# Buffer tags of the output projection's final-norm pass in a five-group hybrid short-conv and RWKV-7 kernel

A Trainium2 kernel in Tile, reviewed for correctness before it was run.

## The reference

~~~python
import math
import jax, jax.numpy as jnp
from jax import lax
import numpy as np
D_MODEL = 1024
BATCH = 1
SEQ = 2048
DEPTH = 1
DEC_BATCH = 8
DEC_SEQ = 8
PAST_LEN = 16384
PAGE_SIZE = 128
MIX_W = D_MODEL
CONV_W = MIX_W // 2
RWKV_W = MIX_W - CONV_W
HEAD_DIM = 64
N_HEADS_RWKV = RWKV_W // HEAD_DIM
N_CONV_GROUPS = CONV_W // HEAD_DIM
CONV_K = 3
DECAY_LORA = 64
A_LORA = 64
CONV_COLS = 4 * CONV_W
RWKV_COLS = 4 * RWKV_W + DECAY_LORA + A_LORA
IN_COLS = CONV_COLS + RWKV_COLS
RMS_EPS = 1e-6
GN_EPS = 64e-5
DECAY_SCALE = math.exp(-0.5)
kernel_name = "hybrid_shortconv_rwkv7_decode_step"
def rms_norm(x, g):
    xf = x.astype(jnp.float32)
    y = xf * lax.rsqrt(jnp.mean(xf * xf, axis=-1, keepdims=True) + RMS_EPS)
    return (y * g.astype(jnp.float32)).astype(x.dtype)
def wkv7_scan(r, w, k, v, kk, a, s0):
    def step(S, inp):
        r_t, w_t, k_t, v_t, kk_t, a_t = inp
        sa = jnp.einsum('bhij,bhj->bhi', S, -kk_t)
        S = (S * w_t[:, :, None, :] + sa[..., :, None] * (kk_t * a_t)[..., None, :]
             + v_t[..., :, None] * k_t[..., None, :])
        o = jnp.einsum('bhij,bhj->bhi', S, r_t)
        return S, o
    xs = tuple(jnp.swapaxes(t, 0, 1) for t in (r, w, k, v, kk, a))
    s_fin, o = lax.scan(step, s0, xs)
    return jnp.swapaxes(o, 0, 1), s_fin
def mixer_layer(x, conv_buf, shift_prev, wkv0, norm_g, w_in, mu_shift, conv_w, w_dec2, w0,
                w_a2, a0, k_k, k_a, r_k, lnx_g, lnx_b, w_out):
    bsz, T, _ = x.shape
    xn = rms_norm(x, norm_g)
    p = xn @ w_in
    pc, pr = p[..., :CONV_COLS], p[..., CONV_COLS:]
    h = pc[..., 0:CONV_W]
    bg = pc[..., CONV_W:2 * CONV_W]
    cg = pc[..., 2 * CONV_W:3 * CONV_W]
    gc = pc[..., 3 * CONV_W:]
    u = cg * h
    u_ext = jnp.concatenate([conv_buf.astype(u.dtype), u], axis=1)
    z = (conv_w[0] * u_ext[:, 0:T] + conv_w[1] * u_ext[:, 1:T + 1]
         + conv_w[2] * u_ext[:, 2:T + 2])
    y_conv = bg * z * jax.nn.silu(gc)
    new_conv = u_ext[:, -(CONV_K - 1):]
    pr_first = shift_prev.astype(xn.dtype) @ w_in[:, CONV_COLS:]
    pr_prev = jnp.concatenate([pr_first[:, None], pr[:, :-1]], axis=1)
    pr = pr + mu_shift * (pr_prev - pr)
    new_shift = xn[:, -1]
    o0 = 3 * RWKV_W
    r = pr[..., 0:RWKV_W]
    k = pr[..., RWKV_W:2 * RWKV_W]
    v = pr[..., 2 * RWKV_W:o0]
    wl = pr[..., o0:o0 + DECAY_LORA]
    al = pr[..., o0 + DECAY_LORA:o0 + DECAY_LORA + A_LORA]
    gr = pr[..., o0 + DECAY_LORA + A_LORA:]
    f32 = jnp.float32
    decay = jnp.exp(-DECAY_SCALE * jax.nn.sigmoid((w0 + jnp.tanh(wl) @ w_dec2).astype(f32)))
    a = jax.nn.sigmoid((a0 + al @ w_a2).astype(f32))
    hs = (bsz, T, N_HEADS_RWKV, HEAD_DIM)
    rf = r.astype(f32).reshape(hs)
    kf = k.astype(f32)
    vf = v.astype(f32).reshape(hs)
    kk = (kf * k_k.astype(f32)).reshape(hs)
    kk = kk / jnp.maximum(jnp.sqrt(jnp.sum(kk * kk, axis=-1, keepdims=True)), 1e-12)
    kf = (kf * (1.0 + (a - 1.0) * k_a.astype(f32))).reshape(hs)
    af = a.reshape(hs)
    wf = decay.reshape(hs)
    o, s_fin = wkv7_scan(rf, wf, kf, vf, kk, af, wkv0.astype(f32))
    mean = jnp.mean(o, axis=-1, keepdims=True)
    var = jnp.mean(jnp.square(o - mean), axis=-1, keepdims=True)
    on = ((o - mean) * lax.rsqrt(var + GN_EPS)).reshape(bsz, T, RWKV_W)
    on = on * lnx_g.astype(f32) + lnx_b.astype(f32)
    bonus = jnp.sum(rf * kf * r_k.astype(f32), axis=-1, keepdims=True) * vf
    y_rwkv = (on + bonus.reshape(bsz, T, RWKV_W)).astype(x.dtype) * jax.nn.silu(gr)
    y = jnp.concatenate([y_conv, y_rwkv], axis=-1) @ w_out
    return x + y, new_conv, new_shift, s_fin.astype(wkv0.dtype)
def setup_inputs(seed: int = 0) -> dict:
    key = jax.random.key(seed)
    ks = jax.random.split(key, 24)
    f = jnp.float32
    nrm = lambda i, shape, s: jax.random.normal(ks[i], shape, f) * s
    return {
        "x_prompt": nrm(0, (BATCH, SEQ, D_MODEL), 1.0),
        "x_sample": nrm(1, (DEC_BATCH, DEC_SEQ, D_MODEL), 1.0),
        "state_conv": nrm(2, (DEPTH, DEC_BATCH, CONV_K - 1, CONV_W), 1.0),
        "state_shift": nrm(3, (DEPTH, DEC_BATCH, D_MODEL), 1.0),
        "state_wkv": nrm(4, (DEPTH, DEC_BATCH, N_HEADS_RWKV, HEAD_DIM, HEAD_DIM), 0.5),
        "norm_g": 1.0 + nrm(5, (DEPTH, D_MODEL), 0.02),
        "w_in": nrm(6, (DEPTH, D_MODEL, IN_COLS), D_MODEL ** -0.5),
        "mu_shift": jax.random.uniform(ks[7], (DEPTH, RWKV_COLS), f, 0.0, 1.0),
        "conv_w": nrm(8, (DEPTH, CONV_K, CONV_W), CONV_K ** -0.5),
        "w_dec2": nrm(9, (DEPTH, DECAY_LORA, RWKV_W), 0.1),
        "w0": nrm(10, (DEPTH, RWKV_W), 0.5) + 1.0,
        "w_a2": nrm(11, (DEPTH, A_LORA, RWKV_W), 0.1),
        "a0": nrm(12, (DEPTH, RWKV_W), 0.1),
        "k_k": 0.85 + nrm(13, (DEPTH, RWKV_W), 0.05),
        "k_a": 1.0 + nrm(14, (DEPTH, RWKV_W), 0.05),
        "r_k": nrm(15, (DEPTH, N_HEADS_RWKV, HEAD_DIM), 0.1),
        "lnx_g": 1.0 + nrm(16, (DEPTH, RWKV_W), 0.02),
        "lnx_b": nrm(17, (DEPTH, RWKV_W), 0.02),
        "w_out": nrm(18, (DEPTH, MIX_W, D_MODEL), MIX_W ** -0.5),
        "final_norm_g": 1.0 + nrm(19, (D_MODEL,), 0.02),
    }
def reference(x_prompt, x_sample, state_conv, state_shift, state_wkv, norm_g, w_in, mu_shift,
              conv_w, w_dec2, w0, w_a2, a0, k_k, k_a, r_k, lnx_g, lnx_b, w_out, final_norm_g):
    dt = x_prompt.dtype
    hp, hs = x_prompt, x_sample
    conv_p, shift_p, wkv_p, conv_s, shift_s, wkv_s = [], [], [], [], [], []
    for l in range(DEPTH):
        params = (norm_g[l], w_in[l], mu_shift[l], conv_w[l], w_dec2[l], w0[l], w_a2[l], a0[l],
                  k_k[l], k_a[l], r_k[l], lnx_g[l], lnx_b[l], w_out[l])
        hp, cp, sp, wp = mixer_layer(
            hp, jnp.zeros((BATCH, CONV_K - 1, CONV_W), dt), jnp.zeros((BATCH, D_MODEL), dt),
            jnp.zeros((BATCH, N_HEADS_RWKV, HEAD_DIM, HEAD_DIM), state_wkv.dtype), *params)
        hs, cs, ss, ws = mixer_layer(hs, state_conv[l], state_shift[l], state_wkv[l], *params)
        conv_p.append(cp); shift_p.append(sp); wkv_p.append(wp)
        conv_s.append(cs); shift_s.append(ss); wkv_s.append(ws)
    y_prompt = rms_norm(hp, final_norm_g)
    y_sample = rms_norm(hs, final_norm_g)
    return (y_prompt, y_sample, jnp.stack(conv_p), jnp.stack(shift_p), jnp.stack(wkv_p),
            jnp.stack(conv_s), jnp.stack(shift_s), jnp.stack(wkv_s))
_first_inputs = setup_inputs
def setup_inputs(seed=0):
    import zlib
    import numpy as np
    out = dict(_first_inputs(seed))
    spreads = {}
    factors = {}
    for name, (base, spread) in spreads.items():
        noise = np.random.default_rng([zlib.crc32(name.encode()), seed]).standard_normal(out[name].shape)
        drawn = base * np.exp(spread * noise) if base else spread * noise
        out[name] = __import__('jax').numpy.asarray(drawn.astype(out[name].dtype))
    for name, factor in factors.items():
        out[name] = (out[name] * factor).astype(out[name].dtype)
    return out
_narrow_inputs = setup_inputs
def setup_inputs(seed=0):
    out = dict(_narrow_inputs(seed))
    wider = {'k_k': 6.25, 'lnx_g': 10.43, 'lnx_b': 11.02, 'final_norm_g': 3.19}
    for name, times in wider.items():
        mean = out[name].mean()
        out[name] = (mean + times * (out[name] - mean)).astype(out[name].dtype)
    return out
_drawn_inputs = setup_inputs
def setup_inputs(seed=0):
    import zlib
    import numpy as np
    out = dict(_drawn_inputs(seed))
    spreads = {}
    factors = {}
    for name, (base, spread) in spreads.items():
        noise = np.random.default_rng([zlib.crc32(name.encode()), seed]).standard_normal(out[name].shape)
        drawn = base * np.exp(spread * noise) if base else spread * noise
        out[name] = __import__('jax').numpy.asarray(drawn.astype(out[name].dtype))
    for name, factor in factors.items():
        out[name] = (out[name] * factor).astype(out[name].dtype)
    return out
~~~

## The kernel before

This version deadlocked:

~~~text
DeadlockException: Deadlock detected!
Tile so_1776_9536 (needed by I-9537, InstMemset from kernel.py::734) is waiting for a slot of tag 'so' of pool 'small' (bufs=1); all of that tag's slots are held by so_1230_6359.
Tile xr_1274_6575 (needed by I-6576, InstDMACopy from kernel.py::195) is waiting for a slot of tag 'xr' of pool 'tmp' (bufs=2); all of that tag's slots are held by xr_1222_6321, xr_1256_6487.
Tile W_1328_6852 (needed by I-6853, InstMemset from kernel.py::373) is waiting for a slot of tag 'W' of pool 'tmp' (bufs=1); all of that tag's slots are held by W_1162_5950.
Tile u_1483_7811 (needed by I-7842, InstActivation from kernel.py::103) is waiting for a slot of tag 'u' of pool 'tmp' (bufs=2); all of that tag's slots are held by u_1209_6264, u_1367_7152.
Tile xi_1528_8114 (needed by I-8115, InstTensorCopy from kernel.py::502) is waiting for a slot of tag 'xi' of pool 'pair' (bufs=1); all of that tag's slots are held by xi_1380_7235.
Tile ox_1237_6395 (needed by I-6396, InstDMACopy from kernel.py::753) is waiting for a slot of tag 'ox' of pool 'tmp' (bufs=2); all of that tag's slots are held by ox_1235_6385, ox_1236_6390.
Tile Q_1146_5862 (needed by I-5970, InstTensorScalarPtr from kernel.py::406) is waiting for a slot of tag 'Q' of pool 'small' (bufs=2); all of that tag's slots are held by Q_1004_5031, Q_856_4194.
[cut]
~~~

~~~python
import math
from contextlib import ExitStack
import concourse.bass as bass
import concourse.tile as tile
from concourse import mybir
from concourse._compat import with_exitstack
F32 = mybir.dt.float32
F32R = mybir.dt.float32r
BF16 = mybir.dt.bfloat16
I32 = mybir.dt.int32
AF = mybir.ActivationFunctionType
ALU = mybir.AluOpType
PSUM = bass.MemoryType.PSUM
DRAM = bass.MemoryType.DRAM
D = 1024
CW = 512
HD = 64
KT = D // 128
SEQ = 2048
NB, NS = 8, 8
SAMP = NB * NS
NPAIR = 4
CH = 64
NG = 5
G0, GN = 256, 448
NC = 7
CONV_COLS = 4 * CW
NIN = 33
DS = math.exp(-0.5)
RMS_EPS = 1e-6
GN_EPS = 64e-5
MAGIC = float(0x5F3759DF)
TW = 452
C_ID, C_BONES, C_ONES, C_HSEL, C_X0 = 0, 128, 256, 384, 386
NCONST = 642
C_MASK, C_SMASK, C_SCM, C_SCS, C_BM = 0, 192, 384, 832, 896
NMASK = 904
P_MU, P_KK, P_KA, P_RK, P_LG, P_LB, P_W0, P_A0, P_CW, P_FG = 0, 17, 21, 25, 29, 33, 37, 41, 45, 57
NPRM = 65
def constants():
    import numpy as np
    c = np.zeros((128, NCONST), np.float32)
    m = np.zeros((128, NMASK), np.float32)
    p = np.arange(128)
    s = p % 64
    t = np.arange(64)
    c[:, C_ID:C_ID + 128] = p[:, None] == p[None, :]
    c[:, C_BONES:C_BONES + 128] = (p[:, None] // 64) == (p[None, :] // 64)
    c[:, C_ONES:C_ONES + 128] = 1.0
    c[:, C_HSEL] = p < 64
    c[:, C_HSEL + 1] = p >= 64
    j = np.arange(8)
    c[:, C_X0:C_X0 + 256] = (np.arange(32)[None, None, :] == j[None, :, None] * 4 + p[:, None, None] // 32).reshape(
        128, 256)
    strict = (s[:, None] < t[None, :])
    incl = (s[:, None] <= t[None, :])
    same = (s[:, None] // 8 == t[None, :] // 8)
    for i, w in enumerate((strict, incl, strict)):
        m[:, C_MASK + i * 64:C_MASK + i * 64 + 64] = w
        m[:, C_SMASK + i * 64:C_SMASK + i * 64 + 64] = w & same
    m[:, C_SCM:C_SCM + GN] = (np.arange(GN) % 64 != 0)[None, :]
    m[:, C_SCS:C_SCS + 64] = (t % 8 != 0)[None, :]
    m[:, C_BM:C_BM + 8] = (s[:, None] // 8) == np.arange(8)[None, :]
    return c, m
class Group:
    def __init__(self, q):
        self.q, self.samp = q, q == 0
        self.np = G0 if self.samp else GN
        self.c0 = 74 if self.samp else 0
        self.cols = self.c0 + self.np
        self.o = SAMP if self.samp else 0
        self.nt = self.np + self.o
        self.tok = 0 if self.samp else G0 + (q - 1) * GN
        self.nch = self.np // CH
        self.e = 1 if self.samp else 0
        self.n = self.nch + self.e
@with_exitstack
def trunk_kernel(ctx, tc, I, O):
    nc = tc.nc
    act, dve, pe, pool, sync = nc.scalar, nc.vector, nc.tensor, nc.gpsimd, nc.sync
    pools = {}
    for nm in ("const", "xn", "w", "pair", "tmp", "small", "ch"):
        pools[nm] = ctx.enter_context(tc.tile_pool(name=nm, bufs=1))
    psum = ctx.enter_context(tc.tile_pool(name="psum", bufs=1, space=PSUM))
    dram = ctx.enter_context(tc.tile_pool(name="dram", bufs=1, space=DRAM))
    cnt = [0]
    def T(pool, shape, tag, bufs=1, dt=F32):
        cnt[0] += 1
        return pools[pool].tile(shape, dt, tag=tag, bufs=bufs, name=f"{tag}_{cnt[0]}")
    def DT(shape, tag, bufs=1):
        cnt[0] += 1
        return dram.tile(shape, F32, tag=tag, bufs=bufs, name=f"{tag}_{cnt[0]}")
    def PS(shape, tag, bufs):
        cnt[0] += 1
        return psum.tile(shape, F32, tag=tag, bufs=bufs, name=f"{tag}_{cnt[0]}")
    def AX(shape):
        return PS(shape, "ax", 2)
    def CX(shape):
        return PS(shape, "cx", 1)
    def tmp():
        return T("tmp", [128, TW], "t", 4)
    def copy(out, in_, scale=1.0, bias=0.0):
        act.activation(out=out, in_=in_, func=AF.Copy, scale=scale, bias=bias)
    def stt(out, in0, scalar, in1, op0=ALU.mult, op1=ALU.mult, eng=dve):
        eng.scalar_tensor_tensor(out=out, in0=in0, scalar=scalar, in1=in1, op0=op0, op1=op1)
    def tt(out, in0, in1, op):
        dve.tensor_tensor(out=out, in0=in0, in1=in1, op=op)
    def mul(out, in0, in1):
        tt(out, in0, in1, ALU.mult)
    def heads():
        return ((0, slice(0, 64)), (1, slice(64, 128)))
    def other(h):
        return slice(64 - 64 * h, 128 - 64 * h)
    def mm(out, lhsT, rhs, start=True, stop=True):
        pe.matmul(out, lhsT=lhsT, rhs=rhs, start=start, stop=stop)
    groups = [Group(q) for q in range(NG)]
    yd = [DT([D, g.nt], f"yd{g.q}") for g in groups]
    xo = [DT([D, g.nt], f"xo{g.q}") for g in groups]
    wsp = [DT([2, 128, KT, 128], f"wsp{i}") for i in range(NIN + 8)]
    wdsp = [DT([2, 128, 256], f"wdsp{i}") for i in range(NPAIR)]
    cst = T("const", [128, NCONST], "cst")
    warm = T("small", [128, 1], "ss", 2)
    pool.memset(warm, 0.0)
    act.activation(out=warm, in_=warm, func=AF.Square)
    ident = cst[:, C_ID:C_ID + 128]
    bones = cst[:, C_BONES:C_BONES + 128]
    ones = cst[:, C_ONES:C_ONES + 128]
    hsel = cst[:, C_HSEL:C_HSEL + 2]
    x0 = cst[:, C_X0:C_X0 + 256]
    msk = T("const", [128, NMASK], "msk", 1, BF16)
    bmask = msk[:, C_BM:C_BM + 8]
    grow = T("const", [128, D], "grow")
    prm = T("const", [128, NPRM], "prm")
    stc = T("const", [128, 4, 16], "stc")
    def load_params():
        act.dma_start(out=cst[:, 128:], in_=I["consts"][:, 128:])
        act.dma_start(out=prm, in_=I["params"])
        act.dma_start(out=stc, in_=I["state_conv"])
    def load_masks():
        for q in range(2):
            m = slice(q * NMASK // 2, (q + 1) * NMASK // 2)
            t = tmp()[:, :NMASK // 2]
            act.dma_start(out=t, in_=I["masks"][:, m])
            pool.tensor_copy(out=msk[:, m], in_=t)
    def pcol(base, i):
        return prm[:, base + i:base + i + 1]
    omm = T("const", [128, 17], "omm")
    nkk = T("const", [128, 4], "nkk")
    hwa = T("const", [128, 8], "hwa")
    hka = T("const", [128, 4], "hka")
    c0 = T("const", [128, 4], "c0")
    carry = T("const", [128, 17], "carry")
    ucarry = T("const", [128, 4, 2], "ucarry")
    pool.memset(ucarry, 0.0)
    def derive():
        dve.tensor_scalar(out=omm, in0=prm[:, P_MU:P_MU + 17], scalar1=-1.0, scalar2=1.0, op0=ALU.mult, op1=ALU.add)
        dve.tensor_scalar(out=nkk, in0=prm[:, P_KK:P_KK + 4], scalar1=-1.0, scalar2=None, op0=ALU.mult)
        dve.tensor_scalar(out=hwa, in0=prm[:, P_W0:P_W0 + 8], scalar1=0.5, scalar2=None, op0=ALU.mult)
        dve.tensor_scalar(out=hka, in0=prm[:, P_KA:P_KA + 4], scalar1=0.5, scalar2=None, op0=ALU.mult)
        dve.tensor_scalar(out=c0, in0=hka, scalar1=-1.0, scalar2=1.0, op0=ALU.mult, op1=ALU.add)
    sst = []
    for p in range(NPAIR):
        t = T("const", [128, 64], f"sst{p}")
        pool.memset(t, 0.0)
        sst.append(t)
    def rsqrt(x, n, rows=128, tag="x"):
        w = {"g": NC, "x": 4}[tag]
        y = T("small", [128, w], "nwy" + tag, 2)[:rows, :n]
        a = T("small", [128, w], "nwa" + tag, 2)[:rows, :n]
        dve.tensor_scalar(out=a.bitcast(I32), in0=x.bitcast(I32), scalar1=1, scalar2=None,
                          op0=ALU.logical_shift_right)
        dve.tensor_scalar(out=y.bitcast(I32), in0=a.bitcast(I32), scalar1=-1.0, scalar2=MAGIC,
                          op0=ALU.mult, op1=ALU.add)
        for _ in range(3):
            mul(a, y, y)
            stt(a, a, -0.5, x)
            stt(y, a, 1.5, y, ALU.add, ALU.mult)
        return y
    def split(hi, lo, src, eng=dve):
        copy(hi, src)
        eng.tensor_tensor(out=lo, in0=src, in1=hi.bitcast(F32), op=ALU.subtract)
    XB = [[T("xn", [128, KT, GN], f"x{n}{i}", 1, F32R) for n in "hl"] for i in range(2)]
    def xprep(G):
        h, l = (t[:, :, 0:G.cols] for t in XB[G.q % 2])
        rows = []
        if G.samp:
            act.dma_start(out=ident, in_=I["consts"][:, 0:128])
            sr = T("small", [128, 144], "sub", 1)[:, :KT * NB].rearrange("p (k b) -> p k b", k=KT)
            rows.append((I["x_sample"], SAMP, None))
        for i in range(0, G.np, 128):
            n = min(128, G.np - i)
            rows.append((I["x_prompt"][G.tok + i:G.tok + i + n, :], n, G.c0 + i))
        for i, (src, n, o) in enumerate(rows):
            xt = T("tmp", [128, D], "xr", 2)[:n]
            sync.dma_start(out=xt, in_=src)
            if G.samp and i == 0:
                sync.dma_start(out=grow, in_=I["norm_g"].partition_broadcast(128).rearrange("p a d -> p (a d)"))
                act.dma_start(out=sr, in_=I["state_shift"])
                load_params()
            ss = T("small", [128, 1], "ss", 2)[:n]
            junk = T("ch", [128, KT, 64], "c2", 4)[:n].bitcast(BF16)
            act.activation(out=junk, in_=xt.rearrange("p (k c) -> p k c", k=KT), func=AF.Square, accum_out=ss)
            dve.tensor_scalar(out=ss, in0=ss, scalar1=1.0 / D, scalar2=RMS_EPS, op0=ALU.mult, op1=ALU.add)
            r = rsqrt(ss, 1, n)
            stt(xt, xt, r, grow[:n])
            if o is None:
                pool.memset(h[:, :, 72:74].bitcast(F32), 0.0)
                pool.memset(l[:, :, 72:74].bitcast(F32), 0.0)
                hv = h[:, :, 0:72].rearrange("p k (b j) -> p k b j", j=9)
                lv = l[:, :, 0:72].rearrange("p k (b j) -> p k b j", j=9)
                split(hv[:, :, :, 0], lv[:, :, :, 0], sr)
                pool.dma_start(out=O["shift_s"], in_=xt[7:SAMP:8, :])
                ps = AX([128, KT, SAMP])
                for k in range(KT):
                    pe.transpose(out=ps[:, k, :], in_=xt[:, k * 128:(k + 1) * 128], identity=ident[:SAMP, :SAMP])
                split(hv[:, :, :, 1:9], lv[:, :, :, 1:9], ps.rearrange("p k (b j) -> p k b j", j=8))
                continue
            for a in range(2):
                ps = AX([128, 4, n])
                for k in range(4):
                    kk = a * 4 + k
                    pe.transpose(out=ps[:, k, :], in_=xt[:, kk * 128:(kk + 1) * 128], identity=ident[:n, :n])
                split(h[:, a * 4:a * 4 + 4, o:o + n], l[:, a * 4:a * 4 + 4, o:o + n], ps)
            if G.q == NG - 1 and i == len(rows) - 1:
                act.dma_start(out=O["shift_p"], in_=xt[n - 1:n, :])
            yield
    def load_w(i, first):
        wh = T("w", [128, KT, 128], "wh", 3, F32R)
        wl = T("w", [128, KT, 128], "wl", 3, F32R)
        if not first:
            pool.dma_start(out=wh, in_=wsp[i][0])
            pool.dma_start(out=wl, in_=wsp[i][1])
            return wh, wl
        for k in (slice(0, 4), slice(4, 8)):
            raw = T("w", [128, 4, 128], "wr", 2)
            sync.dma_start(out=raw, in_=I["w_io"][i][:, k, :])
            split(wh[:, k, :], wl[:, k, :], raw, pool)
        sync.dma_start(out=wsp[i][0], in_=wh.bitcast(F32))
        sync.dma_start(out=wsp[i][1], in_=wl.bitcast(F32))
        return wh, wl
    def product(i, first, xh, xl):
        wh, wl = load_w(i, first)
        ps = PS([128, xh.shape[-1]], "pj", 2)
        for k in range(KT):
            mm(ps, wh[:, k, :], xh[:, k, :], start=(k == 0), stop=False)
            mm(ps, wh[:, k, :], xl[:, k, :], start=False, stop=False)
            mm(ps, wl[:, k, :], xh[:, k, :], start=False, stop=(k == KT - 1))
        return ps
    def project(G, col):
        return product(col // 128, G.q == 0, *(t[:, :, 0:G.cols] for t in XB[G.q % 2]))
    def s9(ap):
        return ap[:, 0:72].rearrange("p (b j) -> p b j", j=9)
    def s8(ap):
        return ap[:, 0:64].rearrange("p (b j) -> p b j", j=8)
    def conv_group(G, g):
        n = G.np
        u = T("tmp", [128, TW], "u", 2)
        z = T("tmp", [128, GN], "z", 2)
        sp = 80 if G.samp else 0
        us = u[:, 0:80].rearrange("p (b j) -> p b j", j=10)
        up = u[:, sp:sp + 2 + n]
        zp = z[:, G.o:G.o + n]
        ps = project(G, g * 128)
        if G.samp:
            copy(us[:, :, 2:10], s9(ps)[:, :, 1:9])
            copy(us[:, :, 0:2], stc[:, g, :].rearrange("p (b j) -> p b j", j=2))
        copy(up[:, 0:2], ucarry[:, g, :])
        copy(up[:, 2:], ps[:, G.c0:G.cols])
        yield
        ps = project(G, 2 * CW + g * 128)
        if G.samp:
            mul(us[:, :, 2:10], us[:, :, 2:10], s9(ps)[:, :, 1:9])
            zs = s8(z)
            copy(zs, us[:, :, 0:8], scale=pcol(P_CW, g))
            stt(zs, us[:, :, 1:9], pcol(P_CW, 4 + g), zs, ALU.mult, ALU.add)
            stt(zs, us[:, :, 2:10], pcol(P_CW, 8 + g), zs, ALU.mult, ALU.add)
            cs = T("small", [128, 8, 2], "csv")
            copy(cs, us[:, :, 8:10])
            act.dma_start(out=O["conv_s"][:, g, :], in_=cs.rearrange("p b j -> p (b j)"))
        mul(up[:, 2:], up[:, 2:], ps[:, G.c0:G.cols])
        copy(ucarry[:, g, :], up[:, n:n + 2])
        copy(zp, up[:, 0:n], scale=pcol(P_CW, g))
        for j in (1, 2):
            t = tmp()[:, 0:n]
            copy(t, up[:, j:j + n], scale=pcol(P_CW, 4 * j + g))
            pool.tensor_tensor(out=zp, in0=zp, in1=t, op=ALU.add)
        if G.q == NG - 1:
            act.dma_start(out=O["conv_p"][:, g, :], in_=ucarry[:, g, :])
        yield
        def each(fn):
            if G.samp:
                fn(s8(z), lambda ps: s9(ps)[:, :, 1:9], lambda t: s8(t))
            fn(zp, lambda ps: ps[:, G.c0:G.cols], lambda t: t[:, 0:n])
        ps = project(G, CW + g * 128)
        each(lambda zz, f, _: mul(zz, zz, f(ps)))
        yield
        ps = project(G, 3 * CW + g * 128)
        def one(zz, f, ft):
            t = ft(tmp())
            act.activation(out=t, in_=f(ps), func=AF.Tanh, scale=0.5)
            stt(t, t, 1.0, f(ps), ALU.add, ALU.mult)
            mul(zz, zz, t)
        each(one)
        sync.dma_start(out=yd[G.q][g * 128:(g + 1) * 128, :], in_=z[:, 0:G.nt])
        yield
    def shifted(G, i, ps, out):
        mb = tmp()
        if not G.samp:
            copy(mb[:, 0:1], carry[:, i:i + 1])
        n = G.cols
        copy(mb[:, 1:1 + n], ps, scale=pcol(P_MU, i))
        copy(carry[:, i:i + 1], mb[:, n:n + 1])
        om = omm[:, i:i + 1]
        if G.samp:
            stt(s8(out), s9(ps)[:, :, 1:9], om, s9(mb[:, 1:])[:, :, 0:8], ALU.mult, ALU.add)
        stt(out[:, G.o:G.nt], ps[:, G.c0:n], om, mb[:, G.c0:n], ALU.mult, ALU.add)
    LP = [[T("pair", [128, NC, 128], f"L{h}{i}") for h in range(2)] for i in range(2)]
    GP = [[T("pair", [128, NC, 128], f"G{h}{i}") for h in range(2)] for i in range(2)]
    ABP = [T("pair", [128, NC + 1, 64], f"AB{i}") for i in range(2)]
    XD = [T("pair", [128, 128], f"xd{i}") for i in range(2)]
    NA = T("pair", [128, 32, 32], "na")
    def clear_blocks():
        pool.memset(NA, 0.0)
        for i in range(2):
            pool.memset(ABP[i], 0.0)
            for h, hs in heads():
                pool.memset(GP[i][h][other(h), :, other(h)], 0.0)
        for t in XD:
            pool.memset(t, 0.0)
    class Pair:
        def __init__(self, G, p):
            self.G, self.p = G, p
            i = (G.q * NPAIR + p) % 2
            self.L, self.Gm, self.AB = LP[i], GP[i], ABP[i]
            self.v, self.sg, self.bv = (T("pair", [128, GN], t, 2) for t in ("v", "sg", "bv"))
            self.Q = T("small", [128, NC], "Q", 2)
            self.wc = T("small", [128, NC], "wc", 2)
            self.wcs = T("small", [128, 8], "wcs", 2) if G.samp else None
    def lora_tiles(G):
        la = [T("pair", [128, GN], f"la{i}", 1, F32R) for i in range(2)]
        t = tmp()[:, :G.nt]
        shifted(G, 12, project(G, CONV_COLS + 3 * CW), t)
        act.activation(out=t[0:64], in_=t[0:64], func=AF.Tanh)
        for i, hs in heads():
            hi, lo = la[i][hs, :G.nt], la[i][64 - 64 * i:128 - 64 * i, :G.nt]
            copy(hi, t[hs])
            dve.tensor_tensor(out=lo, in0=t[hs], in1=hi.bitcast(F32), op=ALU.subtract)
        return la
    def rwkv_pair(S, la):
        G, p = S.G, S.p
        nt, L, AB, Gm = G.nt, S.L, S.AB, S.Gm
        kb, rr = (T("tmp", [128, GN], "kr", 2)[:, :nt] for _ in range(2))
        wdh, wdl = (T("pair", [128, 256], n, 1, F32R) for n in ("wdh", "wdl"))
        if G.q == 0:
            ws = tmp()[:, 0:256]
            sync.dma_start(out=ws, in_=I["w_da"][p])
            split(wdh, wdl, ws, pool)
            sync.dma_start(out=wdsp[p][0], in_=wdh.bitcast(F32))
            sync.dma_start(out=wdsp[p][1], in_=wdl.bitcast(F32))
        else:
            pool.dma_start(out=wdh, in_=wdsp[p][0])
            pool.dma_start(out=wdl, in_=wdsp[p][1])
        shifted(G, 4 + p, project(G, CONV_COLS + CW + p * 128), kb)
        yield
        pd, pa = AX([128, nt]), AX([128, nt])
        for ps, cs, l in ((pd, slice(0, 128), la[0]), (pa, slice(128, 256), la[1])):
            mm(ps, wdh[:, cs], l[:, :nt], start=True, stop=False)
            mm(ps, wdl[:, cs], l[:, :nt], start=False, stop=True)
        w = T("tmp", [128, NC * 65], "W", 1)
        wo = 72 if G.samp else 0
        wp = w[:, wo:wo + G.nch * 65].rearrange("p (c j) -> p c j", j=65)
        wsv = w[:, 0:72].rearrange("p (b j) -> p b j", j=9)
        pool.memset(wp[:, :, 0:1], 1.0)
        if G.samp:
            pool.memset(wsv[:, :, 0:1], 1.0)
        parts = [(0, SAMP, slice(0, 1), wsv, 8)] if G.samp else []
        parts.append((G.o, G.np, slice(G.e, G.n), wp, 64))
        sq, td, ta = (T("tmp", [128, GN], n, 1)[:, :nt] for n in ("sq", "td", "ta"))
        cc, cum = sq, td
        act.activation(out=sq, in_=kb, func=AF.Square, scale=pcol(P_KK, p))
        np_ = (G.nch + 1) // 2
        pq = AX([128, 5, 2])
        for j in range(np_):
            a = G.o + j * 128
            b = min(128, nt - a)
            mm(pq[0:b, j, :], sq[:, a:a + b], hsel)
        if G.samp:
            mm(pq[0:64, 4, :], sq[:, 0:64], hsel)
        act.activation(out=td, in_=pd, func=AF.Tanh, scale=0.5, bias=hwa[:, p:p + 1])
        copy(td, td, scale=0.5, bias=0.5)
        act.activation(out=ta, in_=pa, func=AF.Tanh, scale=0.5, bias=hwa[:, 4 + p:5 + p])
        act.activation(out=cc, in_=ta, func=AF.Identity, scale=hka[:, p:p + 1], bias=c0[:, p:p + 1])
        copy(ta, ta, scale=0.5, bias=0.5)
        for o, n, chs, Wv, j in parts:
            m = msk[:, C_SCS:C_SCS + n] if j == 8 else msk[:, C_SCM:C_SCM + n]
            dve.tensor_tensor_scan(out=cum[:, o:o + n], data0=m, data1=td[:, o:o + n], initial=0.0,
                                   op0=ALU.mult, op1=ALU.add)
            act.activation(out=Wv[:, :, 1:j + 1], in_=cum[:, o:o + n].rearrange("p (c j) -> p c j", j=j),
                           func=AF.Exp, scale=-DS)
            copy(S.wcs if j == 8 else S.wc[:, 0:G.nch], Wv[:, :, j])
        wi = cum
        act.activation(out=wi, in_=cum, func=AF.Exp, scale=DS)
        for h, hs in heads():
            for par in range(2):
                m = (G.nch + 1 - par) // 2
                dve.tensor_scalar(out=S.Q[hs, G.e + par:G.n:2], in0=pq[par * 64:par * 64 + 64, 0:m, h],
                                  scalar1=1e-24, scalar2=None, op0=ALU.max)
            if G.samp:
                dve.tensor_scalar(out=S.Q[hs, 0:1], in0=pq[0:64, 4, h:h + 1], scalar1=1e-24, scalar2=None,
                                  op0=ALU.max)
        dve.reciprocal(out=S.Q[:, 0:G.n], in_=S.Q[:, 0:G.n])
        bk = T("pair", [128, NC, 2, 64], "bk", 1)
        stt(ta, kb, pcol(P_KK, p), ta)
        for o, n, chs, Wv, j in parts:
            lo = L[0][:, chs, 0:64]
            if j == 8:
                lo = lo.rearrange("p c (b j) -> p (c b) j", j=8)
            stt(lo, kb[:, o:o + n].rearrange("p (c j) -> p c j", j=j), nkk[:, p:p + 1], Wv[:, :, 0:j])
        for h, hs in heads():
            pool.tensor_tensor(out=bk[hs, 0:G.n, h, :], in0=ta[hs].rearrange("p (c j) -> p c j", j=64),
                               in1=wi[hs].rearrange("p (c j) -> p c j", j=64), op=ALU.mult)
        mul(kb, kb, cc)
        for h, hs in heads():
            mul(bk[hs, 0:G.n, 1 - h, :], kb[hs].rearrange("p (c j) -> p c j", j=64),
                wi[hs].rearrange("p (c j) -> p c j", j=64))
        shifted(G, p, project(G, CONV_COLS + p * 128), rr)
        yield
        for o, n, chs, Wv, j in parts:
            lo = L[0][:, chs, 64:128]
            if j == 8:
                lo = lo.rearrange("p c (b j) -> p (c b) j", j=8)
            mul(lo, rr[:, o:o + n].rearrange("p (c j) -> p c j", j=j), Wv[:, :, 1:j + 1])
            copy(L[1][64:128, chs, 64:128], L[0][64:128, chs, 0:64])
            copy(L[1][64:128, chs, 0:64], L[0][64:128, chs, 64:128])
        stt(rr, rr, pcol(P_RK, p), kb)
        def amat(ca, n, smask=False):
            c0_ = C_SMASK if smask else C_MASK
            pas = [AX([128, n, 128]) for h in range(2)]
            for i in range(n):
                for h, hs in heads():
                    mm(pas[h][:, i, :], bk[hs, ca + i].rearrange("p a t -> p (a t)"), L[h][hs, ca + i, :])
            def m(rows, o, w):
                return msk[rows, c0_ + o:c0_ + o + w].unsqueeze(1).to_broadcast([64, n, w])
            cs = slice(ca, ca + n)
            for h, hs in heads():
                mul(AB[hs, cs, :], pas[h][hs, :, hs], m(hs, 0, 64))
            pool.tensor_tensor(out=AB[:, cs, :], in0=AB[:, cs, :],
                               in1=S.Q[:, cs].unsqueeze(2).to_broadcast([128, n, 64]), op=ALU.mult)
            for h, hs in heads():
                mul(L[h][other(h), cs, :], pas[h][other(h)], m(other(h), 64 * h, 128))
                mul(Gm[h][hs, cs, other(h)], pas[h][hs, :, other(h)], m(hs, 64, 64))
        def tokens(ca, n):
            pb = CX([128, n, 128])
            for i in range(n):
                pe.transpose(out=pb[:, i, :], in_=bk[:, ca + i].rearrange("p a t -> p (a t)"), identity=ident)
            for h, hs in heads():
                copy(Gm[h][:, ca:ca + n, hs], pb[:, :, hs])
        spans = [(0, 1, True)] if G.samp else []
        spans += [(G.e + a, min(4, G.nch - a), False) for a in range(0, G.nch, 4)]
        for s in spans:
            amat(*s)
        store_blocks(S)
        for s in spans:
            tokens(*s[:2])
        pb = AX([128, nt])
        mm(pb, bones, rr)
        copy(S.bv[:, :nt], pb)
        shifted(G, 8 + p, project(G, CONV_COLS + 2 * CW + p * 128), S.v)
        yield
        pool.tensor_tensor(out=S.bv[:, :nt], in0=S.bv[:, :nt], in1=S.v[:, :nt], op=ALU.mult)
        g = T("tmp", [128, GN], "kr", 2)[:, :nt]
        shifted(G, 13 + p, project(G, CONV_COLS + 3 * CW + 128 + p * 128), g)
        t = tmp()[:, :nt]
        act.activation(out=t, in_=g, func=AF.Tanh, scale=0.5)
        stt(S.sg[:, :nt], t, 1.0, g, ALU.add, ALU.mult)
        yield
    def subst(na, x, n, par):
        rows = na.shape[0]
        cw = x.shape[1]
        for s in range(n - 1):
            w = min(s // par + 1, cw)
            m = n - 1 - s
            t = T("small", [128, 144], "sub", 1)[:rows, :w * m].rearrange("p (c t) -> p c t", t=m)
            mul(t, x[:, 0:w, s:s + 1].to_broadcast([rows, w, m]),
                na[:, s, s + 1:n].unsqueeze(1).to_broadcast([rows, w, m]))
            tt(x[:, 0:w, s + 1:n], x[:, 0:w, s + 1:n], t, ALU.add)
            if s % 4 == 3:
                yield
    def store_blocks(S):
        G = S.G
        S.dn = DT([2, 2, G.nch, 32, 32], f"dn{G.nch}", 2)
        for h in range(2):
            for b in range(2):
                r = h * 64 + b * 32
                sync.dma_start(out=S.dn[h, b].rearrange("c s t -> s c t"),
                               in_=S.AB[r:r + 32, G.e:G.n, b * 32:b * 32 + 32])
    def inverse(S):
        G = S.G
        e, nch, U, AB = G.e, G.nch, 4 * G.nch, S.AB
        na = NA
        x = T("pair", [128, 8, 32], "xi", 1)
        pool.tensor_copy(out=x.rearrange("p c t -> p (c t)"), in_=x0)
        for q in range(4):
            sync.dma_start(out=na[q * 32:q * 32 + U], in_=S.dn.rearrange("h b c s t -> (h b c) s t"))
        if G.samp:
            ab = AB[:, 0, :]
            dd = T("small", [128, 8], "dd", 1)
            dve.tensor_reduce(out=dd, in_=ab.rearrange("p (b t) -> p t b", t=8), axis=mybir.AxisListType.X, op=ALU.add)
            nas = T("small", [16, 8, 8], "nas", 1)
            sync.dma_start(out=nas, in_=dd)
            xs_ = T("small", [16, 8, 8], "xis", 1)
            pool.memset(xs_, 0.0)
            pool.memset(xs_.rearrange("p c t -> p (c t)")[:, 0::9], 1.0)
            yield from subst(nas, xs_, 8, 1)
            d2 = T("small", [128, 8], "dd", 1)
            sync.dma_start(out=d2, in_=xs_)
            mul(ab.rearrange("p (b t) -> p b t", t=8), d2.unsqueeze(1).to_broadcast([128, 8, 8]),
                bmask.unsqueeze(2).to_broadcast([128, 8, 8]))
        yield
        yield from subst(na, x, 32, 4)
        dx = DT([2, 2, nch, 8, 4, 32], f"dx{nch}", 2)
        for q in range(4):
            sync.dma_start(out=dx[:, :, :, :, q, :].rearrange("h b c s t -> (h b c) s t"), in_=x[q * 32:q * 32 + U])
        for h in range(2):
            for b in range(2):
                r = h * 64 + b * 32
                sync.dma_start(out=AB[r:r + 32, e:e + nch, b * 32:b * 32 + 32],
                               in_=dx[h, b].rearrange("c s q t -> (s q) c t"))
        yield
        ty = T("pair", [128, 2, NC, 32], "ty", 1)
        t1, ys = ty[:, 0, 0:nch], ty[:, 1, 0:nch]
        dve.transpose(out=t1, in_=AB[:, e:e + nch, 0:32])
        py = CX([128, nch, 32])
        for c in range(nch):
            for h in range(2):
                a, b = h * 64, h * 64 + 32
                mm(py[b:b + 32, c, :], AB[a:a + 32, e + c, 32:64], t1[a:a + 32, c, :])
        copy(ys[32:64], py[32:64])
        dve.tensor_copy(out=ys[96:128], in_=py[96:128])
        yield
        pt = CX([128, nch, 32])
        for c in range(nch):
            for h in range(2):
                a, b = h * 64, h * 64 + 32
                mm(pt[a:a + 32, c, :], ys[b:b + 32, c, :], AB[b:b + 32, e + c, 32:64])
        copy(AB[0:32, e:e + nch, 32:64], pt[0:32])
        dve.tensor_copy(out=AB[64:96, e:e + nch, 32:64], in_=pt[64:96])
    def group_tiles(S, ca, n):
        sv = T("ch", [128, 4, 2, 64], "sv", 2)
        o = ca * 64
        m = (n + 1) // 2
        pv = CX([128, m, 128])
        for i in range(m):
            w = min(128, n * 64 - i * 128)
            pe.transpose(out=pv[0:w, i, :], in_=S.v[:, o + i * 128:o + i * 128 + w], identity=ident)
        svv = sv.rearrange("p (i r) h v -> p i r h v", r=2)
        for par in range(2):
            rows = slice(par * 64, par * 64 + 64)
            k = (n + 1 - par) // 2
            if k:
                copy(svv[64:128, 0:k, par, 0, :], pv[rows, 0:k, 0:64])
                copy(svv[0:64, 0:k, par, 1, :], pv[rows, 0:k, 64:128])
        return sv
    def chain_banks():
        return [PS([128, 2, 4, 64], f"ch{h}", 1) for h in range(2)] + [PS([128, 4, 128], "cu", 1)]
    def chunk(S, c, wc, sv, i, nxt, pc, sample=None):
        for h, hs in heads():
            mm(pc[h][:, 0, i, :], S.L[h][:, c, :], sv[:, i, h, :])
        xd = XD[i % 2]
        if sample is None:
            tS = T("ch", [128, 64], "tS", 2)
            for h, hs in heads():
                copy(tS[hs], sv[hs, i, h, :], scale=S.wc[hs, wc:wc + 1])
            dve.tensor_copy(out=xd[0:64, 0:64], in_=pc[0][0:64, 0, i, :])
            copy(xd[64:128, 64:128], pc[1][64:128, 0, i, :])
        else:
            for h, hs in heads():
                tt(xd[hs, hs], pc[h][hs, 0, i, :], sample[hs], ALU.add)
        pu = pc[2][:, i, :]
        mm(pu, S.AB[:, c:c + 2, :].rearrange("p c t -> p (c t)"), xd)
        dve.tensor_scalar(out=sv[0:64, i, 0, :], in0=pu[0:64, 0:64], scalar1=S.Q[0:64, c:c + 1], scalar2=None,
                          op0=ALU.mult)
        copy(sv[64:128, i, 1, :], pu[0:64, 64:128], scale=S.Q[64:128, c:c + 1])
        for h, hs in heads():
            mm(pc[h][:, 1, i, :], S.Gm[h][:, c, :], sv[:, i, h, :])
        if sample is None:
            for h, hs in heads():
                stt(nxt(h)[hs], pc[h][hs, 1, i, :], S.wc[hs, wc:wc + 1], tS[hs], ALU.mult, ALU.add)
    def wkv(S):
        G, p = S.G, S.p
        ob = T("ch", [128, 8, 64], "c2", 4)
        if G.samp:
            sample_chunk(S, ob)
            yield
        spans = [(G.e + a, min(4, G.nch - a)) for a in range(0, G.nch, 4)]
        sv = group_tiles(S, *spans[0])
        for h, hs in heads():
            pool.tensor_copy(out=sv[hs, 0, h, :], in_=sst[p][hs])
        for gi, (ca, n) in enumerate(spans):
            nsv = sv
            pc = chain_banks()
            for i in range(n):
                if i < n - 1:
                    nxt = lambda h, t=sv, j=i + 1: t[:, j, h, :]
                elif gi == len(spans) - 1:
                    nxt = lambda h: sst[p]
                else:
                    nsv = group_tiles(S, *spans[gi + 1])
                    nxt = lambda h, t=nsv: t[:, 0, h, :]
                chunk(S, ca + i, ca + i - G.e, sv, i, nxt, pc)
                if i < n - 1:
                    yield
            for h, hs in heads():
                os_ = other(h)
                o_ = ob[os_, ca:ca + n, :]
                copy(o_, pc[h][os_, 0, 0:n, :])
                tt(o_, pc[h][os_, 1, 0:n, :], o_, ALU.add)
            sv = nsv
            yield
        if G.q == NG - 1:
            sync.dma_start(out=O["wkv_p"][p], in_=sst[p])
        gn_out(S, ob)
        yield
    def sample_chunk(S, ob):
        p = S.p
        s0 = T("ch", [128, 8, 64], "c2", 4)
        act.dma_start(out=s0, in_=I["state_wkv"][p])
        sv = group_tiles(S, 0, 1)
        pool.memset(sv[0:64, 0, 0, :], 0.0)
        pool.memset(sv[64:128, 0, 1, :], 0.0)
        pp_ = CX([128, 8, 2, 8])
        for b in range(8):
            for h, hs in heads():
                mm(pp_[hs, b], s0[hs, b, :], S.L[h][hs, 0, :].rearrange("p (a t) -> p a t", a=2)[:, :, b * 8:b * 8 + 8])
        pts = T("ch", [128, 8, 64], "c2", 4)[:, :2]
        for a in range(2):
            for h, hs in heads():
                copy(pts[hs, a, :].rearrange("p (b j) -> p b j", j=8), pp_[hs, :, a ^ h, :])
        pt = CX([128, 128])
        pe.transpose(out=pt, in_=pts.rearrange("p a t -> p (a t)"), identity=ident)
        xo_ = T("ch", [128, 8, 64], "c2", 4)[:, :2]
        for h, hs in heads():
            copy(xo_[hs, 0, :], pt[0:64, hs])
            copy(xo_[other(h), 1, :], pt[64:128, hs])
        pc = chain_banks()
        chunk(S, 0, None, sv, 0, None, pc, sample=xo_[:, 0, :])
        for h, hs in heads():
            os_ = other(h)
            tt(xo_[os_, 1, :], pc[h][os_, 0, 0, :], xo_[os_, 1, :], ALU.add)
            tt(ob[os_, 0, :], pc[h][os_, 1, 0, :], xo_[os_, 1, :], ALU.add)
        zm = T("ch", [128, 8, 64], "c2", 4)
        pm = CX([128, 8, 64])
        for h, hs in heads():
            mul(zm, sv[:, 0, h, :].unsqueeze(1).to_broadcast([128, 8, 64]),
                bmask.unsqueeze(2).to_broadcast([128, 8, 64]))
            mm(pm[hs], S.Gm[h][:, 0, hs], zm)
            if h == 0:
                zm = T("ch", [128, 8, 64], "c2", 4)
        tt(s0, pm, s0, ALU.add)
        mul(s0, s0, S.wcs.unsqueeze(2).to_broadcast([128, 8, 64]))
        sync.dma_start(out=O["wkv_s"][p], in_=s0)
    def gn_out(S, ob):
        G, p = S.G, S.p
        e, n = G.e, G.n
        st = T("small", [128, NC, 6], "st", 1)[:, :n]
        for i in range(n):
            dve.bn_stats(out=st[:, i, :], in_=ob[:, i, :])
        a = T("small", [128, NC], "ga", 1)[:, :n]
        m = T("small", [128, NC], "gm", 1)[:, :n]
        v = T("small", [128, NC], "gv", 1)[:, :n]
        tt(a, st[:, :, 1], st[:, :, 4], ALU.subtract)
        mul(a, a, a)
        tt(m, st[:, :, 1], st[:, :, 4], ALU.add)
        tt(v, st[:, :, 2], st[:, :, 5], ALU.add)
        stt(v, a, 16.0, v, ALU.mult, ALU.add)
        dve.tensor_scalar(out=v, in0=v, scalar1=1.0 / 64, scalar2=GN_EPS, op0=ALU.mult, op1=ALU.add)
        r = rsqrt(v, n, 128, "g")
        stt(m, m, -0.5, r)
        for i in range(n):
            act.activation(out=ob[:, i, :], in_=ob[:, i, :], func=AF.Identity, scale=r[:, i:i + 1],
                           bias=m[:, i:i + 1])
        yo = T("ch", [128, 8 * 64], "c2", 4)[:, :n * 64]
        m2 = (G.nch + 1) // 2
        pt = CX([128, m2, 128])
        for i in range(m2):
            w = min(128, (G.nch - 2 * i) * 64)
            pe.transpose(out=pt[0:w, i, :], in_=ob[:, e + 2 * i:e + 2 * i + w // 64, :].rearrange("p c v -> p (c v)"),
                         identity=ident)
        for par in range(2):
            k = (G.nch + 1 - par) // 2
            for h, hs in heads():
                def ev(ap):
                    return ap[hs].rearrange("p (c t) -> p c t", t=64)[:, e + par:n:2, :]
                stt(ev(yo), pt[par * 64:par * 64 + 64, 0:k, other(h)], pcol(P_LG, p)[hs], ev(S.bv[:, :n * 64]),
                    ALU.mult, ALU.add)
        if e:
            pt = CX([64, 128])
            pe.transpose(out=pt, in_=ob[:, 0, :], identity=ident)
            for h, hs in heads():
                stt(yo[hs, 0:64], pt[:, other(h)], pcol(P_LG, p)[hs], S.bv[hs, 0:64], ALU.mult, ALU.add)
        stt(yo, yo, pcol(P_LB, p), S.sg[:, :n * 64], ALU.add, ALU.mult)
        sync.dma_start(out=yd[G.q][CW + p * 128:CW + (p + 1) * 128, :], in_=yo)
    def out_group(G):
        nt = G.nt
        yh, yl = (t[:, :, 0:nt] for t in XB[G.q % 2])
        for k in range(KT):
            raw = tmp()[:, :nt]
            sync.dma_start(out=raw, in_=yd[G.q][k * 128:(k + 1) * 128, :])
            copy(yh[:, k, :], raw, scale=0.5)
            stt(yl[:, k, :], raw, 0.5, yh[:, k, :].bitcast(F32), ALU.mult, ALU.subtract)
        acc = T("tmp", [128, GN], "acc", 1)[:, :nt]
        for m in range(8):
            f = slice(m * 128, (m + 1) * 128)
            xt = T("tmp", [128, GN], "ox", 2)[:, :nt]
            if G.samp:
                sync.dma_start(out=xt[:, 0:SAMP], in_=I["xs_t"][f, :])
            sync.dma_start(out=xt[:, G.o:nt], in_=I["xp_t"][f, G.tok:G.tok + G.np])
            ps = product(NIN + m, G.q == 0, yh, yl)
            tt(xt, ps, xt, ALU.add)
            if m == 0:
                act.activation(out=acc, in_=xt, func=AF.Square)
            else:
                t = tmp()[:, :nt]
                act.activation(out=t, in_=xt, func=AF.Square)
                pool.tensor_tensor(out=acc, in0=acc, in1=t, op=ALU.add)
            sync.dma_start(out=xo[G.q][f, :], in_=xt)
            yield
        nf, w = nt // 128, nt % 128
        pr = AX([128, 4])
        for i in range(nf + (w > 0)):
            b = min(128, nt - i * 128)
            mm(pr[0:b, i:i + 1], acc[:, i * 128:i * 128 + b], ones[:, 0:1])
        s = T("small", [128, 4], "so", 1)
        pool.memset(s, 1.0)
        for rows, cs in ((128, slice(0, nf)), (w, slice(nf, nf + 1))):
            if rows:
                dve.tensor_scalar(out=s[0:rows, cs], in0=pr[0:rows, cs], scalar1=1.0 / D, scalar2=RMS_EPS,
                                  op0=ALU.mult, op1=ALU.add)
        r = rsqrt(s, 4)
        dg = tmp()[:, :nt]
        pR = AX([128, nt])
        for i in range(nf + (w > 0)):
            b = min(128, nt - i * 128)
            c = slice(i * 128, i * 128 + b)
            copy(dg[0:b, c], ident[0:b, 0:b], scale=r[0:b, i:i + 1])
            mm(pR[:, c], ones[0:b, :], dg[0:b, c])
        R = acc
        copy(R, pR)
        yield
        for m in range(8):
            f = slice(m * 128, (m + 1) * 128)
            t = T("tmp", [128, GN], "ox", 2)[:, :nt]
            sync.dma_start(out=t, in_=xo[G.q][f, :])
            stt(t, t, pcol(P_FG, m), R)
            if G.samp:
                act.dma_start(out=O["y_s"][f, :], in_=t[:, 0:SAMP])
            act.dma_start(out=O["y_p"][f, G.tok:G.tok + G.np], in_=t[:, G.o:nt])
            if m % 4 == 3:
                yield
    tasks = []
    def advance(n):
        for _ in range(n):
            while tasks:
                try:
                    next(tasks[0])
                    break
                except StopIteration:
                    tasks.pop(0)
    def chain(S):
        yield from inverse(S)
        yield
        yield from wkv(S)
    def run(gen, n):
        for _ in gen:
            advance(n)
    clear_blocks()
    run(xprep(groups[0]), 0)
    derive()
    load_masks()
    out = iter(())
    pre = iter(())
    for G in groups:
        la = lora_tiles(G)
        for p in range(NPAIR):
            S = Pair(G, p)
            run(rwkv_pair(S, la), 2)
            tasks.append(chain(S))
            if p == 1 and G.q:
                out = out_group(groups[G.q - 1])
            if p == (1 if G.q == 0 else 3) and G.q < NG - 1:
                pre = xprep(groups[G.q + 1])
            for _ in conv_group(G, p):
                advance(2)
                next(pre, None)
                for _ in range(1 if p < 3 else 4):
                    next(out, None)
    while tasks:
        advance(1)
    run(out, 0)
    run(out_group(groups[-1]), 0)
_OUTS = [("y_p", (D, SEQ)), ("y_s", (D, SAMP)), ("conv_p", (128, 4, 2)), ("shift_p", (1, D)),
         ("wkv_p", (NPAIR, 128, HD)), ("conv_s", (128, 4, 16)), ("shift_s", (NB, D)),
         ("wkv_s", (NPAIR, 128, NB, HD))]
def layout(inputs):
    import numpy as np
    def cols(name):
        return np.asarray(inputs[name]).reshape(-1, 128).T
    def tiles(name):
        return np.asarray(inputs[name]).reshape(KT, 128, -1, 128).transpose(2, 1, 0, 3)
    a = {n: np.asarray(inputs[n]) for n in inputs}
    r = {
        "consts": constants()[0],
        "masks": constants()[1],
        "params": np.concatenate([cols(n) for n in ("mu_shift", "k_k", "k_a", "r_k", "lnx_g", "lnx_b", "w0", "a0",
                                                    "conv_w", "final_norm_g")], axis=1),
        "w_da": np.concatenate([np.tile(a[n][0].reshape(64, NPAIR, 128).transpose(1, 0, 2), (1, 2, 1))
                                for n in ("w_dec2", "w_a2")], axis=2),
        "state_conv": a["state_conv"].reshape(NB * 2, 4, 128).transpose(2, 1, 0),
        "state_shift": a["state_shift"].reshape(NB, KT, 128).transpose(2, 1, 0),
        "state_wkv": a["state_wkv"].reshape(NB, NPAIR, 2, HD, HD).transpose(1, 2, 4, 0, 3).reshape(
            NPAIR, 128, NB, HD),
        "w_io": np.concatenate([tiles("w_in"), tiles("w_out")]),
        "norm_g": a["norm_g"],
        "x_prompt": a["x_prompt"][0],
        "x_sample": a["x_sample"].reshape(SAMP, D),
        "xp_t": a["x_prompt"][0].T,
        "xs_t": a["x_sample"].reshape(SAMP, D).T,
    }
    return {n: np.ascontiguousarray(v) for n, v in r.items()}
def kernel(**inputs):
    import concourse.bacc as bacc
    from concourse.bass_utils import run_bass_kernel_spmd
    nc = bacc.Bacc("TRN2", target_bir_lowering=False, num_devices=1)
    arrays, I, O = {}, {}, {}
    for name, a in layout(inputs).items():
        arrays[f"in_{name}"] = a
        I[name] = nc.dram_tensor(f"in_{name}", a.shape, mybir.dt.from_np(a.dtype), kind="ExternalInput").ap()
    for name, shape in _OUTS:
        O[name] = nc.dram_tensor(f"out_{name}", shape, F32, kind="ExternalOutput").ap()
    with tile.TileContext(nc) as tc:
        trunk_kernel(tc, I, O)
    r = run_bass_kernel_spmd(nc, [arrays], core_ids=[0])
    o = {name: r.results[0][f"out_{name}"].reshape(shape) for name, shape in _OUTS}
    return (o["y_p"].T.reshape(1, SEQ, D), o["y_s"].T.reshape(NB, NS, D),
            o["conv_p"].transpose(2, 1, 0).reshape(1, 1, 2, CW), o["shift_p"].reshape(1, 1, D),
            o["wkv_p"].reshape(1, 1, 8, HD, HD).transpose(0, 1, 2, 4, 3),
            o["conv_s"].transpose(2, 1, 0).reshape(1, NB, 2, CW), o["shift_s"].reshape(1, NB, D),
            o["wkv_s"].reshape(NPAIR, 2, HD, NB, HD).transpose(3, 0, 1, 4, 2).reshape(1, NB, 8, HD, HD))
~~~

## The change

The output stage runs in two passes: the first forms x + y tile by tile, spills it to DRAM and sums its squares. The second reloads each tile, scales it by the final norm and stores it. The change gives the second pass its own two-slot tag `oy`, so that reloads waiting for the norm factor R no longer occupy the `ox` slots that the next group's first pass needs. The arithmetic and the emission order are unchanged.

~~~diff
--- before.py
+++ after.py
@@ -748,9 +748,9 @@
         copy(R, pR)
         yield
         for m in range(8):
             f = slice(m * 128, (m + 1) * 128)
-            t = T("tmp", [128, GN], "ox", 2)[:, :nt]
+            t = T("tmp", [128, GN], "oy", 2)[:, :nt]
             sync.dma_start(out=t, in_=xo[G.q][f, :])
             stt(t, t, pcol(P_FG, m), R)
             if G.samp:
                 act.dma_start(out=O["y_s"][f, :], in_=t[:, 0:SAMP])
~~~

## The check

The check is the build for the chip, then a run in the instruction-level simulator with its race detector on. The run must end, and the outputs must be finite and agree with the reference within bounds. The ways it can end:

A. it passes
B. a data race: two accesses to the same memory (SBUF, PSUM or DRAM) that nothing orders, a PSUM bank conflict among them
C. a semaphore race: a wait that different increments can meet, or an increment or clear that is not ordered with a wait and can change what the wait sees
D. deadlock or hang: instructions wait on each other for ever, whether the build finds the cycle, the simulator stops, or the run times out
E. NaN or inf turns up in an output or on the way
F. wrong values: finite, but they differ from the reference by more than the check allows
G. a read of memory that was never written or still holds another tile's data, or an access out of bounds
H. the build refuses the kernel: no space, an operand or instruction that the hardware rules do not allow, or a check of the builder such as low-precision accumulation
I. the chip stops the program with an error

## The review, before the run

**The edited tiles.** `oy` is written by the load from `xo`, scaled by `stt(t, t, pcol(P_FG, m), R)` and read by the output DMAs. All of these go through tracked tiles, so Tile orders them. Shapes and dtype match `ox`. No values change.

**SBUF budget.** A new tag adds slots rather than borrowing them: 2 × 448 × 4 = 3584 bytes per partition. Raw bytes per partition, by pool:
- const: 2568 + 1808 + 4096 + 260 + 256 + 248 (small columns) + 1024 = 10260
- xn: 4 × 14336 = 57344
- w: 6 × 4096 + 2 × 2048 = 28672
- pair: L and G 28672, AB 4096, xd 1024, na 4096, v/sg/bv 10752, la 3584, wdh/wdl 2048, bk 3584, xi 1024, ty 1792 = 60672
- tmp before: t 7232, xr 8192, u 3616, z 3584, kr 3584, W 1820, sq/td/ta 5376, acc 1792, ox 3584 = 38780
- small: about 1812
- ch: 8192 + 4096 + 512 = 12800

The total before is 210340. The Trainium skill's SBUF page gives 224 KiB active less 16 KiB of DMA-descriptor scratch, about 208 KiB or 212992 bytes. The old version fitted with about 2.6 KB to spare.

The new total is 213924, over by 932 bytes before any padding. Rounding each slot up to 32 bytes gives about 214400, over by about 1.4 KB. Nothing was shrunk to pay for `oy`. The bf16 masks, `cc, cum = sq, td` and the `junk` view of `c2` show how tight the space already was. Pools must be placed before instructions can take slots, so this should stop the build before any slot deadlock is found.

**Would the deadlock be cured if it fitted?** No. A non-sample chain has 19 steps, while each pair advances only 16 (four `rwkv_pair` yields and four `conv_group` yields, two steps each). The backlog grows.

When pair (1,3) starts, chain (1,1) has six steps left. After two more steps, the second segment is emitted. Counting tiles from there reproduces the reported `W_1162`, and counting from `u_1367` reproduces `xi_1380`, which confirms the lag.

Pair (1,3) shares `LP[1]`, `GP[1]` and `ABP[1]` with pair (1,1). Its `amat` is emitted before chunk 6 of chain (1,1), and it multiplies AB by the new `S.Q` (`Q_1146`).
- `Q_1146` needs a slot held by `Q_856` or `Q_1004`.
- `Q_856` is released only after chunk 6 reads it through `scalar1=S.Q[0:64, c:c+1]`.
- Chunk 6's matmul reads AB, which now depends on `Q_1146`.
- `Q_1004` cannot go first, because chain (1,2) needs the single `ch0`/`ch1`/`cu` banks that chain (1,1) still holds.

That cycle contains no `ox` tile. The waiting `ox_1237` was a consequence.

The same lag lets the second segment of (1,3) overwrite L before chunks 4 to 6 of (1,1) are emitted. Values would therefore be wrong even without the slot cycle.

**Checked and not affected.**
- PSUM: ax 2, cx 1, pj 2, ch0, ch1 and cu make exactly eight banks, unchanged.
- Semaphores: all are generated by Tile; no manual increments or waits exist.
- DRAM `xo`: the store precedes the load in the code and is a tracked tile.
- `R = acc`: rewritten only after the sum-of-squares matmuls read it.
- Uninitialised reads: `oy` is fully loaded over `[:, :nt]` before use.

**Least trusted place:** the `tmp` pool's new tag `oy` against the remaining SBUF. The second is the chain backlog behind `Q`.

Chances: A 1%, B 1%, C 0%, D 33%, E 0%, F 2%, G 1%, H 62%, I 0%.

Forecast: H

## The result

The version was refused by the build.

~~~text
ValueError: Not enough space for pool "ch" with 12.5 kb per partition, max_allocated=0 in MemoryType.SB. There was 10.96875 kb per partition left
  Pool allocated at kernel.py:83
  line 841, in kernel: trunk_kernel(tc, I, O)
~~~

## The repair

A later version passed the same check. Against the failing version:

~~~diff
--- before.py
+++ after.py
@@ -527,8 +527,7 @@
                 sync.dma_start(out=AB[r:r + 32, e:e + nch, b * 32:b * 32 + 32],
                                in_=dx[h, b].rearrange("c s q t -> (s q) c t"))
         yield
-        ty = T("pair", [128, 2, NC, 32], "ty", 1)
-        t1, ys = ty[:, 0, 0:nch], ty[:, 1, 0:nch]
+        t1, ys = na[:, 0:nch, :], na[:, NC:NC + nch, :]
         dve.transpose(out=t1, in_=AB[:, e:e + nch, 0:32])
         py = CX([128, nch, 32])
         for c in range(nch):
@@ -704,7 +703,7 @@
         nt = G.nt
         yh, yl = (t[:, :, 0:nt] for t in XB[G.q % 2])
         for k in range(KT):
-            raw = tmp()[:, :nt]
+            raw = T("tmp", [128, GN], "oy", 2)[:, :nt]
             sync.dma_start(out=raw, in_=yd[G.q][k * 128:(k + 1) * 128, :])
             copy(yh[:, k, :], raw, scale=0.5)
             stt(yl[:, k, :], raw, 0.5, yh[:, k, :].bitcast(F32), ALU.mult, ALU.subtract)
@@ -758,23 +757,21 @@
             if m % 4 == 3:
                 yield
     tasks = []
-    def advance(n):
-        for _ in range(n):
-            while tasks:
-                try:
-                    next(tasks[0])
-                    break
-                except StopIteration:
-                    tasks.pop(0)
+    def drain(task):
+        for _ in task:
+            pass
     def chain(S):
-        yield from inverse(S)
+        for i, _ in enumerate(inverse(S)):
+            if i % 3 == 2:
+                yield
         yield
         yield from wkv(S)
-    def run(gen, n):
-        for _ in gen:
-            advance(n)
+    def advance():
+        for t in list(tasks):
+            if next(t, 0) == 0:
+                tasks.remove(t)
     clear_blocks()
-    run(xprep(groups[0]), 0)
+    drain(xprep(groups[0]))
     derive()
     load_masks()
     out = iter(())
@@ -782,22 +779,25 @@
     for G in groups:
         la = lora_tiles(G)
         for p in range(NPAIR):
+            while len(tasks) > 1:
+                drain(tasks.pop(0))
             S = Pair(G, p)
-            run(rwkv_pair(S, la), 2)
+            for _ in rwkv_pair(S, la):
+                advance()
             tasks.append(chain(S))
             if p == 1 and G.q:
                 out = out_group(groups[G.q - 1])
             if p == (1 if G.q == 0 else 3) and G.q < NG - 1:
                 pre = xprep(groups[G.q + 1])
             for _ in conv_group(G, p):
-                advance(2)
+                advance()
                 next(pre, None)
                 for _ in range(1 if p < 3 else 4):
                     next(out, None)
-    while tasks:
-        advance(1)
-    run(out, 0)
-    run(out_group(groups[-1]), 0)
+    for t in tasks:
+        drain(t)
+    drain(out)
+    drain(out_group(groups[-1]))
 _OUTS = [("y_p", (D, SEQ)), ("y_s", (D, SAMP)), ("conv_p", (128, 4, 2)), ("shift_p", (1, D)),
          ("wkv_p", (NPAIR, 128, HD)), ("conv_s", (128, 4, 16)), ("shift_s", (NB, D)),
          ("wkv_s", (NPAIR, 128, NB, HD))]
~~~

## Which parts matter

Each of these was run through the same check:

- only the part of the repair at lines 530 to 531 (from `ty = T("pair", [128, 2, NC, 32], "ty", 1)`) of the failing version: deadlocked ("DeadlockException: Deadlock detected! / Tile so_1766_9526 (needed by I-9527, InstMemset from kernel.py::733) is waiting for a slot of tag 'so' of pool 'small' (bufs=1); all of that tag's slots are held by so_1224_6353. / Tile xr_1268_6569 (needed by I-6570, InstDMACopy from kernel.py::195) is waiting for a slot of tag 'xr' of pool 'tmp' (bufs=2); all of that tag's slots are held by xr_1216_6315, xr_1250_6481.")
- only the part of the repair at lines 707 to 707 (from `raw = tmp()[:, :nt]`) of the failing version: was refused by the build, as before
- the repair without its part at lines 530 to 531 (from `ty = T("pair", [128, 2, NC, 32], "ty", 1)`) of the failing version: was refused by the build, as before
- the repair without its part at lines 707 to 707 (from `raw = tmp()[:, :nt]`) of the failing version: passed the check

## Why

The fault is the new tag in `t = T("tmp", [128, GN], "oy", 2)[:, :nt]`. A tag adds its own slots to its pool, so `oy` costs 2 × 448 × 4 = 3584 bytes per partition. Nothing else in the change was made smaller.

**How the message arises.** The pools are opened in the order `"const", "xn", "w", "pair", "tmp", "small", "ch"`. The growth is in `tmp`, but the last SBUF pool, `ch`, is the one refused.
- `ch` needs `c2` 4 × 2048, `sv` 2 × 2048 and `tS` 2 × 256. That is 12800 bytes, the 12.5 kb of the message.
- 10.96875 kb left is 11232 bytes, so 1568 bytes are missing.
- Without `oy`, 11232 + 3584 = 14816 bytes would be left, so `ch` would fit with 2016 to spare. This agrees with the version before, which got past allocation and deadlocked.

Summing every tile and rounding each slot to 32 bytes gives 214400 bytes. Against 212992 that predicts a shortfall of 1408. The other 160 bytes are not explained by anything shown.

**What removes the refusal.** The repair at lines 530 to 531 drops `ty`, which is 2 × 7 × 32 × 4 = 1792 bytes. That covers 1568 with 224 to spare. The runs decide it: this part alone gets past the space check and then meets a deadlock, and the rest of the repair without it is refused.

It is a real cure, since less memory is asked for. `t1` and `ys` become `na[:, 0:nch, :]` and `na[:, NC:NC + nch, :]`. With `nch` at most 7 they are disjoint and inside the 32 blocks. They are written after `subst` has finished with `na`, and the next `inverse` reloads the rows whose results it uses.

**The second fault.** Lines 530 to 531 alone then deadlock, so with the separate `oy` tag and enough space the kernel still deadlocks. The repair without its line 707 part passes. That leaves lines 530 to 531 plus the emission-loop hunks (from `def advance(n):` on), so those hunks remove the deadlock.

The code gives a cause. A non-sample chain has 19 steps, and each pair gives out 4 × 2 + 4 × 2 = 16, so chains fall behind. `LP`, `GP` and `ABP` have two sets, and `Q` has two slots. Counting from group 0 (18 steps per chain), chain (1,1) still has six steps when pair (1,3) starts, and both use set 1. In code order:
- First, pair (1,3) writes its `S.Q`, which needs a slot.
- Next, its `amat` multiplies the shared `AB` by that `S.Q`.
- Last, chunk 6 of chain (1,1) reads `AB` and the old `S.Q`.

The new `Q` waits for the old one's last reader, and that reader waits for the `AB` written from the new `Q`. The other `Q` slot belongs to pair (1,2), whose chain needs the single `ch0`, `ch1` and `cu` banks after chain (1,1), so it cannot be freed first. The new `while len(tasks) > 1: drain(tasks.pop(0))` leaves at most one older chain when a pair starts, and that chain uses the other set.

**What has nothing to do with it.** Line 707 puts `raw` on the existing `oy` tag. Alone it is refused as before, and the repair passes without it. Renaming `run` to `drain` where it advanced nothing changes no order.

**Not settled.** The deadlock text of the lines 530 to 531 run is shown only in part, so it does not prove that this `Q` cycle is the one found. The emission-loop hunks were not run separately. Whether they would pass with `ox` in place of `oy` was not run either.

## On a chip

No program comes out of the build, so nothing reaches a chip. The limit is not only a checker's rule: the Trainium skill's SBUF page gives 224 KiB active per partition, less 16 KiB of DMA-descriptor scratch, and this kernel's tiles exceed what remains.

## The review in hindsight

The review named the fault and the letter. The deciding step was to price the tag and add up every pool: "The new total is 213924, over by 932 bytes before any padding." Its rounded estimate, "over by about 1.4 KB", is close to the tool's 1568 bytes. It also placed the refusal before any slot deadlock, which is what happened.

One figure was loose. "The old version fitted with about 2.6 KB to spare" used unrounded sizes, while the message implies 2016 bytes. The conclusion did not depend on it.

Its second claim, that the deadlock would remain if the tiles fitted, was borne out when the `ty` part alone deadlocked. Its step count of 19 against 16 and its six remaining steps follow from the code. The exact cycle through `Q`, and the statement that values would be wrong without it, go further than the runs shown.

## What to carry to other kernels

When a change gives a tile a new tag, price it as slots times bytes per partition and add it to the sum over all pools of that memory, each slot rounded up. The pool named in a space error may be only the last one opened, so look for the growth in the others too. When a deadlock report lists many waiting tags, separate slots for one of them may only move a symptom: here, once space was found, the kernel still deadlocked until the order of emission was changed.
